# A change to a kernel

A Trainium2 kernel in Tile. Each change is traced through the code before it is run; then its result is given, and at the end why.

## The inputs

From the reference program:

~~~python
D_MODEL = 1024
BATCH = 1
SEQ = 512
DEPTH = 2
HEAD_DIM = 64
ATT_HEADS = 6
CONV_GROUPS = 4
RWKV_HEADS = 6
ATT_W = ATT_HEADS * HEAD_DIM
CONV_W = CONV_GROUPS * HEAD_DIM
RWKV_W = RWKV_HEADS * HEAD_DIM
D_MIX = ATT_W + CONV_W + RWKV_W
DIFF_HALF = HEAD_DIM // 2
CONV_K = 3
DECAY_LORA = 64
ICLR_LORA = 64
GATE_LORA = 128
RWKV_SPLITS = (RWKV_W, RWKV_W, RWKV_W, DECAY_LORA, ICLR_LORA, GATE_LORA)
RWKV_COLS = 3 * RWKV_W + DECAY_LORA + ICLR_LORA + GATE_LORA
N_IN = 3 * ATT_W + 3 * CONV_W + RWKV_COLS
D_FF = 4 * D_MODEL
Q_BLOCK = 128
NORM_EPS = 1e-6
GN_EPS = 64e-5
kernel_name = 'hymba_diffattn_shortconv_rwkv7'
_drawn_inputs = setup_inputs
def setup_inputs(seed: int = 0) -> dict:
    key = jax.random.key(seed)
    ks = iter(jax.random.split(key, 32))
    f32 = jnp.float32
    nrm = lambda shape, scale: jax.random.normal(next(ks), shape, f32) * scale
    uni = lambda shape: jax.random.uniform(next(ks), shape, f32)
    L = DEPTH
    return {
        'x': nrm((BATCH, SEQ, D_MODEL), 1.0),
        'norm_mix_g': 1.0 + nrm((L, D_MODEL), 0.02),
        'w_in': nrm((L, D_MODEL, N_IN), D_MODEL ** -0.5),
        'lam_q1': nrm((L, DIFF_HALF), 0.1),
        'lam_k1': nrm((L, DIFF_HALF), 0.1),
        'lam_q2': nrm((L, DIFF_HALF), 0.1),
        'lam_k2': nrm((L, DIFF_HALF), 0.1),
        'subln_g': 1.0 + nrm((L, HEAD_DIM), 0.02),
        'conv_w': nrm((L, CONV_K, CONV_W), CONV_K ** -0.5),
        'shift_mu': uni((L, RWKV_COLS)),
        'rwkv_w0': -6.0 + 5.0 * uni((L, RWKV_W)),
        'rwkv_w_up': nrm((L, DECAY_LORA, RWKV_W), 0.1 * DECAY_LORA ** -0.5),
        'rwkv_a0': nrm((L, RWKV_W), 0.1),
        'rwkv_a_up': nrm((L, ICLR_LORA, RWKV_W), 0.5 * ICLR_LORA ** -0.5),
        'rwkv_g_up': nrm((L, GATE_LORA, RWKV_W), GATE_LORA ** -0.5),
        'rwkv_k_k': 0.85 + nrm((L, RWKV_W), 0.02),
        'rwkv_k_a': 1.0 + nrm((L, RWKV_W), 0.02),
        'rwkv_r_k': nrm((L, RWKV_HEADS, HEAD_DIM), 0.1),
        'lnx_g': 1.0 + nrm((L, RWKV_W), 0.02),
        'lnx_b': nrm((L, RWKV_W), 0.02),
        'w_out': nrm((L, D_MIX, D_MODEL), D_MIX ** -0.5),
        'norm_mlp_g': 1.0 + nrm((L, D_MODEL), 0.02),
        'w_mlp_up': nrm((L, D_MODEL, D_FF), D_MODEL ** -0.5),
        'w_mlp_down': nrm((L, D_FF, D_MODEL), D_FF ** -0.5),
        'final_norm_g': 1.0 + nrm((D_MODEL,), 0.02),
    }
def setup_inputs(seed=0):
    import zlib
    import numpy as np
    out = dict(_drawn_inputs(seed))
    spreads = {}
    factors = {'lam_q1': 4.0,
     'subln_g': 4.887,
     'rwkv_w_up': 8.0,
     'rwkv_a0': 3.852,
     'rwkv_k_k': 5.642,
     'rwkv_k_a': 6.025,
     'lnx_g': 8.0,
     'lnx_b': 7.828,
     'final_norm_g': 2.87}
    for name, (base, spread) in spreads.items():
        noise = np.random.default_rng([zlib.crc32(name.encode()), seed]).standard_normal(out[name].shape)
        drawn = base * np.exp(spread * noise) if base else spread * noise
        out[name] = __import__('jax').numpy.asarray(drawn.astype(out[name].dtype))
    for name, factor in factors.items():
        out[name] = (out[name] * factor).astype(out[name].dtype)
    return out
~~~

## The kernel

This version passes the check below.

~~~python
import math
from contextlib import ExitStack
import numpy as np
import concourse.bass as bass
import concourse.tile as tile
from concourse import mybir
from concourse._compat import with_exitstack
F32 = mybir.dt.float32
F32R = mybir.dt.float32r
BF16 = mybir.dt.bfloat16
I32 = mybir.dt.int32
AF = mybir.ActivationFunctionType
ALU = mybir.AluOpType
AX = mybir.AxisListType
PSUM = bass.MemoryType.PSUM
L = 2
D = 1024
S = 512
P = 128
NK = D // P
NB = S // P
C = 64
NCH = S // C
HD = 64
ATT_H = 6
EPS = 1e-6
GN_EPS = 64e-5
NG_IN = 26
NG_OUT = 8
NG_UP = 32
NG_DN = 32
K_ORD = (0, 5, 3, 1, 6, 4, 2, 7)
K_EARLY = 6
INV_LAG = 0
ORDER = "R0 A0 C0 R0 R1 A0 R0 A1 C1 R1 R2 A1 R1 A2 O0 O2 R2 A2 O4 O6 R2"
NG = NG_IN + NG_OUT + NG_UP + NG_DN
C_GMIX, C_GMLP, C_SUB, C_CONV, C_MU = 0, 8, 16, 17, 23
C_A0, C_KK, C_KA, C_RK, C_LG, C_LB = 34, 37, 40, 43, 46, 49
N_PRM = 52
K_ID, K_TRI, K_CENT, K_BONE, K_GM, K_LV = 0, 128, 256, 384, 512, 640
K_M16 = K_LV + C
K_CAUS = K_M16 + C
K_BO2 = K_CAUS + 128
N_CST = K_BO2 + 2
def _constants():
    c = np.zeros((P, N_CST), np.float32)
    i = np.arange(P)
    same = (i[:, None] // C) == (i[None, :] // C)
    c[:, K_ID:K_ID + P] = np.eye(P)
    c[:, K_TRI:K_TRI + P] = np.where(same & (i[:, None] <= i[None, :]), -math.exp(-0.5), 0.0)
    c[:, K_CENT:K_CENT + P] = np.eye(P) - np.where(same, 1.0 / HD, 0.0)
    c[:, K_BONE:K_BONE + P] = same
    s = (i % C)[:, None]
    t = np.arange(C)[None, :]
    c[:, K_GM:K_GM + C] = s < t
    c[:, K_GM + C:K_GM + 2 * C] = s <= t
    m = 16
    c[:, K_LV:K_LV + C] = (s // (2 * m) == t // (2 * m)) & ((s // m) % 2 == 0) & ((t // m) % 2 == 1)
    c[:, K_M16:K_M16 + C] = s // m == t // m
    c[:, K_CAUS:K_CAUS + P] = np.where(i[None, :] <= i[:, None], 0.0, -3.0e38)
    c[:, K_BO2] = i < C
    c[:, K_BO2 + 1] = i >= C
    return c
@with_exitstack
def tile_trunk(ctx: ExitStack, tc: tile.TileContext, xT, wts, prm_d, cst_d, lora_d, gup_d, lam_d, fin_d, out):
    nc = tc.nc
    act, dve, pool, pe = nc.scalar, nc.vector, nc.gpsimd, nc.tensor
    cp = ctx.enter_context(tc.tile_pool(name="cp", bufs=1))
    wp = ctx.enter_context(tc.tile_pool(name="wp", bufs=2))
    ps = ctx.enter_context(tc.tile_pool(name="ps", bufs=2, space=PSUM))
    dp = ctx.enter_context(tc.tile_pool(name="dp", bufs=2, space=bass.MemoryType.DRAM))
    def psum(tag, bufs, name):
        return ps.tile([P, 512], F32, tag=tag, bufs=bufs, name=name)
    x = [cp.tile([P, S], F32, tag=f"x{j}", name=f"x{j}") for j in range(NK)]
    xv = xT.rearrange("(j p) s -> j p s", p=P)
    for j in range(NK):
        nc.sync.dma_start(x[j], xv[j])
    prm = [cp.tile([P, N_PRM], F32, tag=f"prm{l}", name=f"prm{l}") for l in range(L)]
    for l in range(L):
        nc.scalar.dma_start(prm[l], prm_d[l])
    cst = cp.tile([P, N_CST], F32, tag="cst", name="cst")
    nc.scalar.dma_start(cst, cst_d)
    fin = cp.tile([P, NK], F32, tag="fin", name="fin")
    nc.scalar.dma_start(fin, fin_d)
    lamr = cp.tile([P, L, 2, 2, 32], F32, tag="lamr", name="lamr")
    nc.scalar.dma_start(lamr.rearrange("p a b c d -> p (a b c d)"),
                        lam_d.unsqueeze(0).to_broadcast([P, L * 128]))
    ident = cst[:, K_ID:K_ID + P]
    tri = cst[:, K_TRI:K_TRI + P]
    cent = cst[:, K_CENT:K_CENT + P]
    bone = cst[:, K_BONE:K_BONE + P]
    gmask = cst[:, K_GM:K_GM + P]
    bo2 = cst[:, K_BO2:K_BO2 + 2]
    ones1 = cp.tile([P, 1], F32, tag="ones1", name="ones1")
    dve.memset(ones1, 1.0)
    idb = cp.tile([P, P], BF16, tag="idb", name="idb")
    dve.tensor_copy(idb, ident)
    causb = cp.tile([P, P], BF16, tag="causb", name="causb")
    dve.tensor_copy(causb, cst[:, K_CAUS:K_CAUS + P])
    drv = []
    for l in range(L):
        d = cp.tile([P, 16], F32, tag=f"drv{l}", name=f"drv{l}")
        dve.tensor_scalar(d[:, 0:11], prm[l][:, C_MU:C_MU + 11], -1.0, 1.0, ALU.mult, ALU.add)
        dve.tensor_scalar(d[:, 11:14], prm[l][:, C_KA:C_KA + 3], -1.0, 1.0, ALU.mult, ALU.add)
        li = 0.8 - 0.6 * math.exp(-0.3 * l)
        dve.tensor_scalar(d[:, 14:15], prm[l][:, C_SUB:C_SUB + 1], 1.0 - li, None, ALU.mult)
        drv.append(d)
    lpr = cp.tile([P, L, 2, 32], F32, tag="lpr", name="lpr")
    dve.tensor_tensor(lpr, lamr[:, :, :, 0, :], lamr[:, :, :, 1, :], ALU.mult)
    lsum = cp.tile([P, L, 2], F32, tag="lsum", name="lsum")
    dve.tensor_reduce(lsum, lpr, AX.X, ALU.add)
    lexp = cp.tile([P, L, 2], F32, tag="lexp", name="lexp")
    nlam = cp.tile([P, L], F32, tag="nlam", name="nlam")
    def lam_exp():
        act.activation(lexp.rearrange("p a b -> p (a b)"), lsum.rearrange("p a b -> p (a b)"), AF.Exp)
        for l in range(L):
            li = 0.8 - 0.6 * math.exp(-0.3 * l)
            dve.tensor_tensor(nlam[:, l:l + 1], lexp[:, l, 1:2], lexp[:, l, 0:1], ALU.subtract)
            dve.tensor_scalar(nlam[:, l:l + 1], nlam[:, l:l + 1], 1.0, -li, ALU.mult, ALU.add)
    WB = 3
    def weights(g, k0=0, k1=NK):
        for a in range(k0, k1, 4):
            n = min(4, k1 - a)
            raw = wp.tile([P, 4, P], F32, tag="raw", bufs=WB, name=f"raw{g}_{a}")
            nc.sync.dma_start(raw[:, :n].rearrange("p k c -> p (k c)"), wts[g, :, a * P:(a + n) * P])
            hi = wp.tile([P, 4, P], F32R, tag="whi", bufs=WB, name=f"whi{g}_{a}")
            lo = wp.tile([P, 4, P], F32R, tag="wlo", bufs=WB, name=f"wlo{g}_{a}")
            act.copy(hi[:, :n], raw[:, :n])
            dve.tensor_tensor(lo[:, :n], raw[:, :n], hi[:, :n].bitcast(F32), ALU.subtract)
            for k in range(n):
                yield hi[:, k], lo[:, k]
    last_mm = []
    def mm3(out_ps, w, acts):
        n = len(acts)
        for k, ((whi, wlo), (ahi, alo)) in enumerate(zip(w, acts)):
            pe.matmul(out_ps, whi, ahi, start=(k == 0), stop=False)
            pe.matmul(out_ps, whi, alo, start=False, stop=False)
            ins = pe.matmul(out_ps, wlo, ahi, start=False, stop=(k == n - 1))
            last_mm.append(ins.ins)
    def rsqrt(y, xin, n, mul, add, mx=None):
        xx = cp.tile([P, 24], F32, tag="rsx", bufs=2, name="rsx")[:, :n]
        t = cp.tile([P, 24], F32, tag="rst", bufs=2, name="rst")[:, :n]
        if mx is None:
            dve.tensor_scalar(xx, xin, mul, add, ALU.mult, ALU.add)
        else:
            dve.tensor_scalar(xx, xin, mx, None, ALU.max)
        dve.tensor_scalar(t.bitcast(I32), xx.bitcast(I32), 1, None, ALU.logical_shift_right)
        dve.tensor_scalar(y.bitcast(I32), t.bitcast(I32), -1, 0x5F3759DF, ALU.mult, ALU.add)
        for _ in range(3):
            dve.tensor_tensor(t, y, y, ALU.mult)
            dve.scalar_tensor_tensor(t, t, -0.5, xx, ALU.mult, ALU.mult)
            dve.scalar_tensor_tensor(y, t, 1.5, y, ALU.add, ALU.mult)
    def act_split(hi, lo, src):
        act.copy(hi, src)
        dve.tensor_tensor(lo, src, hi.bitcast(F32), ALU.subtract)
    nrm = {}
    def norm_tile(j, key):
        sq = wp.tile([P, S], F32, tag="sq", bufs=2, name=f"sq{key}_{j}")
        act.activation(sq, x[j], AF.Square)
        if j == 0:
            acc = wp.tile([P, S], F32, tag="acc", bufs=1, name=f"acc{key}")
            nrm[key] = acc
            pool.tensor_copy(acc, sq)
        else:
            pool.tensor_tensor(nrm[key], nrm[key], sq, ALU.add)
    def norm_stat(key, square=False):
        acc = nrm[key]
        pt = psum("rp", 2, f"pss{key}")
        for b in range(NB):
            pe.matmul(pt[:, b:b + 1], acc[:, b * P:(b + 1) * P], ones1, start=True, stop=True)
        r = cp.tile([P, NB], F32, tag="rr", bufs=2, name=f"rr{key}")
        rsqrt(r, pt[:, :NB], NB, 1.0 / D, EPS)
        if square:
            dve.tensor_tensor(r, r, r, ALU.mult)
        rb = psum("rp", 2, f"prb{key}")
        for b in range(NB):
            pe.matmul(rb[:, b * P:(b + 1) * P], r[:, b:b + 1].to_broadcast([P, P]), ident, start=True, stop=True)
        rs = cp.tile([P, S], F32, tag="rs", bufs=1, name=f"rs{key}")
        act.copy(rs, rb)
        return rs
    def scaled(j, gcol, key):
        hi = cp.tile([P, S], F32R, tag=f"ahi{j}", name=f"ahi{key}_{j}")
        lo = cp.tile([P, S], F32R, tag=f"alo{j}", name=f"alo{key}_{j}")
        act.activation(hi, x[j], AF.Identity, scale=gcol)
        dve.scalar_tensor_tensor(lo, x[j], gcol, hi.bitcast(F32), ALU.mult, ALU.subtract)
        return hi, lo
    def head_stat(prod, key, tag, bufs):
        pt = psum(tag, bufs, f"phs{key}")
        for b in range(NB):
            pe.matmul(pt[:, 2 * b:2 * b + 2], prod[:, b * P:(b + 1) * P], bo2, start=True, stop=True)
        return pt[:, :2 * NB]
    def head_bcast(r, key, tag, bufs):
        rb = psum(tag, bufs, f"phb{key}")
        rw = cp.tile([P, 2 * NB, HD], F32, tag="rw", bufs=2, name=f"rw{key}")
        act.copy(rw, r.unsqueeze(2).to_broadcast([P, 2 * NB, HD]))
        for b in range(NB):
            pe.transpose(rb[:, b * P:(b + 1) * P], rw[:, 2 * b:2 * b + 2].rearrange("p h f -> p (h f)"), ident)
        return rb
    for j in range(NK):
        norm_tile(j, "m0")
    acts = [scaled(j, prm[0][:, C_GMIX + j:C_GMIX + j + 1], "m0") for j in range(NK)]
    for l in range(L):
        pr = prm[l]
        dr = drv[l]
        wbase = l * NG
        key = f"m{l}"
        with ExitStack() as mx:
            mp = mx.enter_context(tc.tile_pool(name=f"mp{l}", bufs=1))
            lor = mp.tile([P, 2, 384], F32, tag="pT", bufs=1, name=f"lor{l}")
            nc.scalar.dma_start(lor, lora_d[l])
            gup = mp.tile([P, 384], F32, tag="gup", name=f"gup{l}")
            nc.scalar.dma_start(gup, gup_d[l])
            rs = None
            def proj(g, name):
                nonlocal rs
                pt = psum("mm", 2, f"pj{l}_{g}")
                mm3(pt, weights(wbase + g), acts)
                if rs is None:
                    rs = norm_stat(key)
                return pt
            def tmp(name, tag="tp", bufs=6):
                return mp.tile([P, S], F32, tag=tag, bufs=bufs, name=f"{name}_{l}")
            def shifted(g, n, out, name):
                pt = proj(g, name)
                p = mp.tile([P, S + 1], F32, tag="pe1", bufs=2, name=f"p{name}_{l}")
                dve.memset(p[:, 0:1], 0.0)
                dve.tensor_tensor(p[:, 1:], pt, rs, ALU.mult)
                d = tmp(f"d{name}")
                act.activation(d, p[:, 1:], AF.Identity, scale=dr[:, n:n + 1])
                dve.scalar_tensor_tensor(out, p[:, :S], pr[:, C_MU + n:C_MU + n + 1], d, ALU.mult, ALU.add)
                return out
            zwa = shifted(24, 9, tmp("zwa"), "wa")
            th = tmp("th")
            act.activation(th[:C], zwa[:C], AF.Tanh)
            dve.memset(th[C:C + 1], 1.0)
            sg = mp.tile([P, NB, 384], F32, tag="sg", name=f"sg{l}")
            for b in range(NB):
                pw = psum("rp", 2, f"pw{l}_{b}")
                pe.matmul(pw[:, :384], th[:C + 1, b * P:(b + 1) * P], lor[:C + 1, 0], start=True, stop=True)
                act.activation(sg[:, b], pw[:, :384], AF.Sigmoid)
            av = []
            for t in range(3):
                pa = psum("rp", 2, f"pa{l}_{t}")
                pe.matmul(pa, lor[C:, 1, t * P:(t + 1) * P], zwa[C:], start=True, stop=True)
                a = mp.tile([P, S], F32, tag="av", bufs=3, name=f"av{l}_{t}")
                act.activation(a, pa, AF.Sigmoid, bias=pr[:, C_A0 + t:C_A0 + t + 1])
                av.append(a)
            zg = shifted(25, 10, tmp("zg"), "g")
            sgd = mp.tile([P, S], F32, tag="sgd", name=f"sgd{l}")
            act.activation(sgd, zg, AF.Sigmoid)
            if l == 0:
                lam_exp()
            mixed = [None] * NK
            def mix_out(j, src):
                hi = cp.tile([P, S], F32R, tag=f"ahi{j}", name=f"mhi{l}_{j}")
                lo = cp.tile([P, S], F32R, tag=f"alo{j}", name=f"mlo{l}_{j}")
                act_split(hi, lo, src)
                mixed[j] = (hi, lo)
            def rwkv_pair(t):
                n = f"{l}_{t}"
                zk = shifted(18 + t, 3 + t, tmp(f"zk{t}"), f"k{t}")
                zr = shifted(15 + t, 0 + t, tmp(f"zr{t}"), f"r{t}")
                zvp = mp.tile([P, C + S], F32, tag="zv", bufs=1, name=f"zv{n}")
                dve.memset(zvp[:, :C], 0.0)
                zv = shifted(21 + t, 6 + t, zvp[:, C:], f"v{t}")
                a = av[t]
                dx = mp.tile([P, NCH, C + 1], F32, tag="dx", name=f"dx{n}")
                di = tmp(f"di{t}")
                pl = psum("rp", 2, f"pl{n}")
                for b in range(NB):
                    pe.matmul(pl[:, b * P:(b + 1) * P], sg[:, b, t * P:(t + 1) * P], tri, start=True, stop=True)
                dve.memset(dx[:, :, 0:1], 1.0)
                act.activation(dx[:, :, 1:], pl.rearrange("p (c s) -> p c s", s=C), AF.Exp)
                act.activation(di, pl, AF.Exp, scale=-1.0)
                dc = mp.tile([P, NCH], F32, tag="dc", bufs=2, name=f"dc{n}")
                pool.tensor_copy(dc, dx[:, :, C])
                sq = tmp(f"ksq{t}")
                kcol = pr[:, C_KK + t:C_KK + t + 1]
                act.activation(sq, zk, AF.Square, scale=kcol)
                st = head_stat(sq, f"k{n}", "rp", 2)
                rk = cp.tile([P, 2 * NB], F32, tag="rk", bufs=2, name=f"rk{n}")
                rsqrt(rk, st, 2 * NB, 1.0, 0.0, mx=1e-24)
                rb = head_bcast(rk, f"k{n}", "rp", 2)
                kkn = tmp(f"kkn{t}")
                dve.scalar_tensor_tensor(kkn, zk, kcol, rb, ALU.mult, ALU.mult)
                t1 = tmp(f"t1{t}")
                act.activation(t1, a, AF.Identity, scale=pr[:, C_KA + t:C_KA + t + 1], bias=dr[:, 11 + t:12 + t])
                k2 = tmp(f"k2{t}")
                pool.tensor_tensor(k2, zk, t1, ALU.mult)
                bb = tmp(f"bb{t}")
                pool.tensor_tensor(bb, kkn, a, ALU.mult)
                pd = tmp(f"pd{t}")
                dve.scalar_tensor_tensor(pd, zr, pr[:, C_RK + t:C_RK + t + 1], k2, ALU.mult, ALU.mult)
                pb = psum("rp", 2, f"pb{n}")
                pe.matmul(pb, bone, pd, start=True, stop=True)
                bon = mp.tile([P, S], F32, tag="bon", bufs=2, name=f"bon{n}")
                dve.tensor_tensor(bon, pb, zv, ALU.mult)
                c3 = lambda ap: ap.rearrange("p (c s) -> p c s", s=C)
                wk = mp.tile([P, NCH, 2, 3, C], F32, tag="wk", bufs=2, name=f"wk{n}")
                bk = mp.tile([P, NCH, 2, C], F32, tag="bk", bufs=1, name=f"bk{n}")
                for h in range(2):
                    r = slice(h * C, (h + 1) * C)
                    dve.scalar_tensor_tensor(wk[r, :, h, 0], c3(kkn)[r], -1.0, dx[r, :, :C], ALU.mult, ALU.mult)
                    pool.tensor_tensor(wk[r, :, h, 2], c3(zr)[r], dx[r, :, 1:], ALU.mult)
                    pool.tensor_tensor(bk[r, :, h], c3(bb)[r], c3(di)[r], ALU.mult)
                    dve.tensor_tensor(bk[r, :, 1 - h], c3(k2)[r], c3(di)[r], ALU.mult)
                vs = mp.tile([P, NCH, 2, HD], F32, tag="vs", bufs=2, name=f"vs{n}")
                pv = psum("rp", 2, f"pv{n}")
                pv2 = psum("rp", 2, f"pw2{n}")
                for b in range(NB):
                    pe.transpose(pv[:, b * P:(b + 1) * P], zvp[:, C + b * P:C + (b + 1) * P], ident)
                    pe.transpose(pv2[:, b * P:(b + 1) * P], zvp[:, b * P:(b + 1) * P], ident)
                q4 = lambda ap: ap.rearrange("p (b h v) -> p b h v", h=2, v=HD)
                dve.tensor_copy(vs[:C, 0::2, 1], q4(pv)[:C, :, 1])
                act.copy(vs[C:, 1::2, 0], q4(pv)[C:, :, 0])
                act.copy(vs[C:, 0::2, 0], q4(pv2)[C:, :, 0])
                dve.tensor_copy(vs[:C, 1:7:2, 1], q4(pv2)[:C, 1:4, 1])
                pv3 = psum("rp", 2, f"pw3{n}")
                pe.transpose(pv3[:C, :P], zvp[:, C + 7 * C:], ident)
                act.copy(vs[:C, 7, 1], pv3[:C, HD:P])
                kb = mp.tile([P, NCH, P], F32, tag="kb", bufs=2, name=f"kb{n}")
                for q in range(2):
                    pk = psum("rp", 2, f"pk{n}_{q}")
                    for i in range(4):
                        pe.transpose(pk[:, i * P:(i + 1) * P],
                                     bk[:, 4 * q + i].rearrange("p a s -> p (a s)"), ident)
                    act.copy(kb[:, 4 * q:4 * q + 4], pk.rearrange("p (c f) -> p c f", f=P))
                nn = mp.tile([P, NCH, C], F32, tag="nn", bufs=1, name=f"nn{n}")
                for q in range(2):
                    for h in range(2):
                        r = slice(h * C, (h + 1) * C)
                        o = slice((1 - h) * C, (2 - h) * C)
                        cs = slice(4 * q, 4 * q + 4)
                        pg = psum("rp", 2, f"pg{n}_{q}_{h}")
                        for i in range(4):
                            c = 4 * q + i
                            pe.matmul(pg[:, i * P:(i + 1) * P], bk[r, c].rearrange("p a s -> p (a s)"),
                                      wk[r, c, h, 0::2], start=True, stop=True)
                        g4 = pg.rearrange("p (c a s) -> p c a s", a=2, s=C)
                        act.copy(nn[r, cs], g4[r, :, 0])
                        dve.tensor_tensor(wk[o, cs, h, 0], g4[o, :, 0],
                                          gmask[o, :C].unsqueeze(1).to_broadcast([C, 4, C]), ALU.mult)
                        dve.tensor_tensor(wk[:, cs, h, 1], g4[:, :, 1],
                                          gmask[:, C:].unsqueeze(1).to_broadcast([P, 4, C]), ALU.mult)
                B = 16
                m16 = cst[:, K_M16:K_M16 + C]
                nm = mp.tile([P, NCH, C], F32, tag="ee", bufs=1, name=f"nm{n}")
                pool.tensor_tensor(nm, nn, m16.unsqueeze(1).to_broadcast([P, NCH, C]), ALU.mult)
                nd = mp.tile([P, NCH, B], F32, tag="nd", bufs=1, name=f"nd{n}")
                dve.tensor_reduce(nd, nm.rearrange("p c (i s) -> p c s i", s=B), AX.X, ALU.add)
                dn = dp.tile([NCH, P, B], F32, tag="dn", bufs=2, name=f"dn{n}")
                nc.sync.dma_start(dn.rearrange("c p s -> p c s"), nd)
                nb = mp.tile([C, B, B], F32, tag="nb", bufs=1, name=f"nb{n}")
                nc.sync.dma_start(nb, dn.rearrange("c (i r) s -> (c i) r s", r=B))
                xb = mp.tile([C, B, B], F32, tag="xb", bufs=1, name=f"xb{n}")
                pool.memset(xb, 0.0)
                pool.memset(xb.rearrange("p r s -> p (r s)")[:, 0::B + 1], 1.0)
                for k in range(B - 1, 0, -1):
                    m = B - k
                    tt = mp.tile([C, B * B // 4], F32, tag="tt", bufs=1, name=f"tt{n}_{k}")
                    t3 = tt[:, :k * m].rearrange("p (r s) -> p r s", s=m)
                    pool.tensor_tensor(t3, nb[:, :k, k:k + 1].to_broadcast([C, k, m]),
                                       xb[:, k:k + 1, k:].to_broadcast([C, k, m]), ALU.mult)
                    pool.tensor_tensor(xb[:, :k, k:], xb[:, :k, k:], t3, ALU.add)
                dm = dp.tile([NCH, P, B], F32, tag="dm", bufs=2, name=f"dm{n}")
                nc.sync.dma_start(dm.rearrange("c (i r) s -> (c i) r s", r=B), xb)
                xd = mp.tile([P, NCH, B], F32, tag="xd", bufs=1, name=f"xd{n}")
                nc.sync.dma_start(xd, dm.rearrange("c p s -> p c s"))
                yield
                x16 = mp.tile([P, NCH, C], F32, tag="x16", bufs=1, name=f"x16_{n}")
                dve.tensor_tensor(x16.rearrange("p c (i s) -> p c i s", s=B),
                                  xd.unsqueeze(2).to_broadcast([P, NCH, C // B, B]),
                                  m16.rearrange("p (i s) -> p i s", s=B).unsqueeze(1).to_broadcast([P, NCH, C // B, B]),
                                  ALU.mult)
                flat = lambda ap: ap.rearrange("p c s -> p (c s)")
                lv = cst[:, K_LV:K_LV + C].unsqueeze(1).to_broadcast([P, NCH, C])
                ee = mp.tile([P, NCH, C], F32, tag="ee", bufs=1, name=f"ee{n}")
                pool.tensor_tensor(ee, nn, lv, ALU.mult)
                yi = mp.tile([P, NCH, C], F32, tag="yi", bufs=1, name=f"yi{n}")
                dve.transpose(flat(yi), flat(x16))
                px = psum("rp", 2, f"px{n}")
                with tc.issue_after(last_mm[-1 - INV_LAG]):
                    for c in range(NCH):
                        for h in range(2):
                            r = slice(h * C, (h + 1) * C)
                            pe.matmul(px[r, c * C:(c + 1) * C], ee[r, c], yi[r, c], start=True, stop=True)
                rt = mp.tile([P, NCH, C], F32, tag="rt", bufs=1, name=f"rt{n}")
                act.copy(rt, c3(px))
                px2 = psum("rp", 2, f"py{n}")
                for c in range(NCH):
                    for h in range(2):
                        r = slice(h * C, (h + 1) * C)
                        pe.matmul(px2[r, c * C:(c + 1) * C], rt[r, c], x16[r, c], start=True, stop=True)
                xi = x16
                dve.tensor_tensor(xi, c3(px2), x16, ALU.add)
                yj = mp.tile([P, NCH, C], F32, tag="yi", bufs=1, name=f"yj{n}")
                dve.transpose(flat(yj), flat(xi))
                px = psum("rp", 2, f"pz{n}")
                H = C // 2
                for c in range(NCH):
                    for h in range(2):
                        u0, u1 = slice(h * C, h * C + H), slice(h * C + H, (h + 1) * C)
                        pe.matmul(px[u1, c * H:(c + 1) * H], nn[u0, c, H:], yj[u0, c, :H], start=True, stop=True)
                rt2 = mp.tile([P, NCH, H], F32, tag="rt", bufs=1, name=f"rt2{n}")
                for h in range(2):
                    u1 = slice(h * C + H, (h + 1) * C)
                    act.copy(rt2[u1], px[u1, :NCH * H].rearrange("p (c s) -> p c s", s=H))
                px2 = psum("rp", 2, f"pzz{n}")
                for c in range(NCH):
                    for h in range(2):
                        u0, u1 = slice(h * C, h * C + H), slice(h * C + H, (h + 1) * C)
                        pe.matmul(px2[u0, c * H:(c + 1) * H], rt2[u1, c], xi[u1, c, H:], start=True, stop=True)
                for h in range(2):
                    u0 = slice(h * C, h * C + H)
                    act.copy(xi[u0, :, H:], px2[u0, :NCH * H].rearrange("p (c s) -> p c s", s=H))
                yield
                py = psum("yy", 1, f"pyy{n}")
                RO = [(slice(0, C), slice(C, P)), (slice(C, P), slice(0, C))]
                for c in range(NCH):
                    pu = psum("rc", 1, f"pu{n}_{c}")
                    for h, (r, o) in enumerate(RO):
                        q = slice(0, P) if c else o
                        pe.matmul(pu[r, 0:C], wk[q, c, h, 0], vs[q, c, h], start=True, stop=True)
                    u = mp.tile([P, HD], F32, tag="u", bufs=2, name=f"u{n}_{c}")
                    dve.tensor_copy(u, pu[:, 0:C])
                    dcol = dc[:, c:c + 1]
                    if 0 < c < NCH - 1:
                        sd = mp.tile([P, HD], F32, tag="sd", bufs=2, name=f"sd{n}_{c}")
                    if c:
                        for h, (r, o) in enumerate(RO):
                            pe.matmul(py[r, c * C:(c + 1) * C], vs[r, c, h], wk[r, c, h, 2], start=True, stop=False)
                            if c < NCH - 1:
                                if h == 0:
                                    dve.tensor_scalar(sd[r], vs[r, c, h], dcol[r], None, ALU.mult)
                                else:
                                    act.activation(sd[r], vs[r, c, h], AF.Identity, scale=dcol[r])
                    for h, (r, o) in enumerate(RO):
                        pe.matmul(pu[r, C:2 * C], xi[r, c], u[r], start=True, stop=True)
                    dve.tensor_copy(vs[:C, c, 0], pu[:C, C:2 * C])
                    act.copy(vs[C:, c, 1], pu[C:, C:2 * C])
                    if c < NCH - 1:
                        for h, (r, o) in enumerate(RO):
                            pe.matmul(pu[r, 2 * C:3 * C], kb[:, c, r], vs[:, c, h], start=True, stop=True)
                        for h, (r, o) in enumerate(RO):
                            if c == 0:
                                dve.tensor_scalar(vs[r, c + 1, h], pu[r, 2 * C:3 * C], dcol[r], None, ALU.mult)
                            else:
                                dve.scalar_tensor_tensor(vs[r, c + 1, h], pu[r, 2 * C:3 * C], dcol[r], sd[r],
                                                         ALU.mult, ALU.add)
                    for h, (r, o) in enumerate(RO):
                        pe.matmul(py[r, c * C:(c + 1) * C], vs[:, c, h], wk[:, c, h, 1], start=(c == 0), stop=True)
                y = tmp(f"y{t}", "ty", 2)
                act.copy(y, py)
                pc = psum("rc", 1, f"pc{n}")
                pe.matmul(pc, cent, y, start=True, stop=True)
                ysq = tmp(f"ysq{t}", "ty", 2)
                act.activation(ysq, pc, AF.Square)
                yc = tmp(f"yc{t}", "mix", 4)
                act.activation(yc, pc, AF.Identity, scale=pr[:, C_LG + t:C_LG + t + 1])
                st = head_stat(ysq, f"y{n}", "rc", 1)
                ry = cp.tile([P, 2 * NB], F32, tag="ry", bufs=2, name=f"ry{n}")
                rsqrt(ry, st, 2 * NB, 1.0 / HD, GN_EPS)
                rb = head_bcast(ry, f"y{n}", "rc", 1)
                dve.tensor_tensor(yc, yc, rb, ALU.mult)
                dve.scalar_tensor_tensor(yc, yc, pr[:, C_LB + t:C_LB + t + 1], bon, ALU.add, ALU.add)
                pgt = psum("rc", 1, f"pgt{n}")
                pe.matmul(pgt, gup[:, t * P:(t + 1) * P], sgd, start=True, stop=True)
                dve.tensor_tensor(yc, yc, pgt, ALU.mult)
                mix_out(5 + t, yc)
            def conv(i):
                pc_ = proj(11 + i, f"c{i}")
                cc = tmp(f"cc{i}", "tc", 2)
                dve.tensor_tensor(cc, pc_, rs, ALU.mult)
                pu_ = proj(13 + i, f"u{i}")
                uu = tmp(f"uu{i}", "tc", 2)
                dve.tensor_tensor(uu, pu_, rs, ALU.mult)
                z = mp.tile([P, S + 2], F32, tag="cz", bufs=1, name=f"cz{l}_{i}")
                dve.memset(z[:, 0:2], 0.0)
                pool.tensor_tensor(z[:, 2:], cc, uu, ALU.mult)
                pb_ = proj(9 + i, f"b{i}")
                bg = tmp(f"bg{i}", "tc", 2)
                dve.tensor_tensor(bg, pb_, rs, ALU.mult)
                tap = lambda j: pr[:, C_CONV + 2 * j + i:C_CONV + 2 * j + i + 1]
                y0 = tmp(f"cy{i}", "mix", 4)
                act.activation(y0, z[:, 0:S], AF.Identity, scale=tap(0))
                dve.scalar_tensor_tensor(y0, z[:, 1:S + 1], tap(1), y0, ALU.mult, ALU.add)
                dve.scalar_tensor_tensor(y0, z[:, 2:S + 2], tap(2), y0, ALU.mult, ALU.add)
                pool.tensor_tensor(y0, y0, bg, ALU.mult)
                mix_out(3 + i, y0)
            def att_pair(t):
                n = f"{l}_{t}"
                pq = proj(t, f"q{t}")
                q = mp.tile([P, S], F32, tag="q", bufs=1, name=f"q{n}")
                dve.scalar_tensor_tensor(q, pq, 32 ** -0.5, rs, ALU.mult, ALU.mult)
                pk = proj(3 + t, f"kk{t}")
                k = mp.tile([P, S], F32, tag="k", bufs=1, name=f"k{n}")
                dve.tensor_tensor(k, pk, rs, ALU.mult)
                pv = proj(6 + t, f"vv{t}")
                vf = tmp(f"vf{t}", "ta", 2)
                dve.tensor_tensor(vf, pv, rs, ALU.mult)
                v = mp.tile([P, NB, P], F32, tag="v", bufs=1, name=f"v{n}")
                pt = psum("at", 2, f"pvt{n}")
                for b in range(NB):
                    pe.transpose(pt[:, b * P:(b + 1) * P], vf[:, b * P:(b + 1) * P], ident)
                act.copy(v, pt.rearrange("p (b f) -> p b f", f=P))
                yield
                osq = tmp(f"osq{t}", "ta", 2)
                os_ = tmp(f"os{t}", "ta", 2)
                koff = (0, 4, 7, 9)
                for h in range(2):
                    pT = mp.tile([P, 10, P], F32, tag="pT", bufs=1, name=f"pT{n}_{h}")
                    for b in range(NB):
                        nk = (b + 1) * P
                        pp = []
                        sm = mp.tile([P, 4], F32, tag="sm4", bufs=4, name=f"sm{n}_{h}_{b}")
                        for e in range(2):
                            r = slice(h * C + e * 32, h * C + e * 32 + 32)
                            sc = psum("at", 2, f"sc{n}_{h}_{b}_{e}")
                            pe.matmul(sc[:, :nk], q[r, b * P:(b + 1) * P], k[r, :nk], start=True, stop=False)
                            pe.matmul(sc[:, b * P:nk], idb, causb, start=False, stop=True)
                            mxx = mp.tile([P, 1], F32, tag="mx", bufs=4, name=f"mx{n}_{h}_{b}_{e}")
                            dve.tensor_reduce(mxx, sc[:, :nk], AX.X, ALU.max, negate=True)
                            p_ = mp.tile([P, S], F32, tag="pp", bufs=3, name=f"pp{n}_{h}_{b}_{e}")
                            act.activation(p_[:, :nk], sc[:, :nk], AF.Exp, bias=mxx, accum_out=sm[:, e:e + 1])
                            pp.append(p_)
                        dve.reciprocal(sm[:, 2:4], sm[:, 0:2])
                        dve.tensor_tensor(sm[:, 3:4], sm[:, 3:4], nlam[:, l:l + 1], ALU.mult)
                        dve.tensor_scalar(pp[0][:, :nk], pp[0][:, :nk], sm[:, 2:3], None, ALU.mult)
                        dve.scalar_tensor_tensor(pp[0][:, :nk], pp[1][:, :nk], sm[:, 3:4], pp[0][:, :nk],
                                                 ALU.mult, ALU.add)
                        ptt = psum("at", 2, f"ptt{n}_{h}_{b}")
                        for kk in range(b + 1):
                            pe.transpose(ptt[:, kk * P:(kk + 1) * P], pp[0][:, kk * P:(kk + 1) * P], ident)
                        for kk in range(b + 1):
                            act.copy(pT[:, koff[kk] + b - kk], ptt[:, kk * P:(kk + 1) * P])
                    po = psum("at", 2, f"po{n}_{h}")
                    r = slice(h * C, (h + 1) * C)
                    for kk in range(NB):
                        pe.matmul(po[r, kk * P:], v[:, kk, r],
                                  pT[:, koff[kk]:koff[kk] + NB - kk].rearrange("p b q -> p (b q)"),
                                  start=(kk == 0), stop=(kk == NB - 1))
                    act.activation(osq[r], po[r], AF.Square)
                    act.activation(os_[r], po[r], AF.Identity, scale=dr[r, 14:15])
                st = head_stat(osq, f"o{n}", "at", 2)
                ro = cp.tile([P, 2 * NB], F32, tag="ro", bufs=2, name=f"ro{n}")
                rsqrt(ro, st, 2 * NB, 1.0 / HD, EPS)
                rb = head_bcast(ro, f"o{n}", "at", 2)
                om = tmp(f"om{t}", "mix", 4)
                dve.tensor_tensor(om, os_, rb, ALU.mult)
                mix_out(t, om)
            def out_proj(k0, k1, js):
                for j in js:
                    pt = psum("mm", 2, f"po{l}_{j}_{k0}")
                    mm3(pt, weights(wbase + NG_IN + j, k0, k1), [mixed[k] for k in K_ORD[k0:k1]])
                    dve.tensor_tensor(x[j], pt, x[j], ALU.add)
                    if k1 == NK:
                        norm_tile(j, f"f{l}")
            rw, at = [rwkv_pair(t) for t in range(3)], [att_pair(t) for t in range(3)]
            for step in ORDER.split():
                n = int(step[1:])
                if step[0] == "R":
                    next(rw[n], None)
                elif step[0] == "A":
                    next(at[n], None)
                elif step[0] == "C":
                    conv(n)
                elif step[0] == "O":
                    out_proj(0, K_EARLY, range(n, n + 2))
            out_proj(K_EARLY, NK, range(NK))
        key = f"f{l}"
        acts = [scaled(j, pr[:, C_GMLP + j:C_GMLP + j + 1], key) for j in range(NK)]
        with ExitStack() as mx:
            fp = mx.enter_context(tc.tile_pool(name=f"fp{l}", bufs=1))
            RING = 10
            mids = {}
            rs2 = None
            def up(i):
                pt = psum("mm", 2, f"up{l}_{i}")
                mm3(pt, weights(wbase + NG_IN + NG_OUT + i), acts)
                r = fp.tile([P, S], F32, tag="r", bufs=2, name=f"r{l}_{i}")
                act.activation(r, pt, AF.Relu)
                m = fp.tile([P, S], F32, tag="m", bufs=2, name=f"m{l}_{i}")
                dve.tensor_tensor(m, pt, r, ALU.mult)
                hi = fp.tile([P, S], F32R, tag="mh", bufs=RING, name=f"mh{l}_{i}")
                lo = fp.tile([P, S], F32R, tag="ml", bufs=RING, name=f"ml{l}_{i}")
                act.copy(hi, m)
                pool.tensor_tensor(lo, m, hi.bitcast(F32), ALU.subtract)
                mids[i] = (hi, lo)
            done = 0
            for g in range(4):
                while done < min(32, 8 * g + RING):
                    up(done)
                    done += 1
                    if rs2 is None:
                        rs2 = norm_stat(key, square=True)
                for j in range(NK):
                    pt = psum("mm", 2, f"dn{l}_{g}_{j}")
                    mm3(pt, weights(wbase + NG_IN + NG_OUT + NG_UP + 8 * g + j), [mids[8 * g + k] for k in range(8)])
                    dd = fp.tile([P, S], F32, tag="dd", bufs=3, name=f"dd{l}_{g}_{j}")
                    dve.tensor_tensor(dd, pt, rs2, ALU.mult)
                    (dve if g == 3 else pool).tensor_tensor(x[j], x[j], dd, ALU.add)
                    if g == 3:
                        norm_tile(j, f"m{l + 1}")
        if l + 1 < L:
            acts = [scaled(j, prm[l + 1][:, C_GMIX + j:C_GMIX + j + 1], f"m{l + 1}") for j in range(NK)]
    rs = norm_stat(f"m{L}")
    ov = out.rearrange("(j p) s -> j p s", p=P)
    for j in range(NK):
        o = wp.tile([P, S], F32, tag="sq", bufs=2, name=f"ob{j}")
        dve.scalar_tensor_tensor(o, x[j], fin[:, j:j + 1], rs, ALU.mult, ALU.mult)
        nc.sync.dma_start(ov[j], o)
def _cols(v):
    return np.ascontiguousarray(v.reshape(-1, P).T)
def _layout(inputs):
    a = {k: np.asarray(v) for k, v in inputs.items()}
    xT = np.ascontiguousarray(a["x"].reshape(S, D).T)
    def groups(w):
        k, n = w.shape
        return w.reshape(k // P, P, n // P, P).transpose(2, 1, 0, 3)
    w = np.empty((L * NG, P, NK, P), np.float32)
    for l in range(L):
        b = l * NG
        w[b:b + NG_IN] = groups(a["w_in"][l])
        b += NG_IN
        w[b:b + NG_OUT] = groups(a["w_out"][l])[:, :, K_ORD]
        b += NG_OUT
        w[b:b + NG_UP] = groups(a["w_mlp_up"][l])
        b += NG_UP
        for g in range(4):
            w[b + 8 * g:b + 8 * g + 8] = groups(a["w_mlp_down"][l][g * D:(g + 1) * D])
    prm = np.zeros((L, P, N_PRM), np.float32)
    lora = np.zeros((L, P, 2, 384), np.float32)
    for l in range(L):
        prm[l, :, C_GMIX:C_GMIX + 8] = _cols(a["norm_mix_g"][l])
        prm[l, :, C_GMLP:C_GMLP + 8] = _cols(a["norm_mlp_g"][l])
        prm[l, :, C_SUB] = np.tile(a["subln_g"][l], 2)
        for j in range(3):
            prm[l, :, C_CONV + 2 * j:C_CONV + 2 * j + 2] = _cols(a["conv_w"][l, j])
        prm[l, :, C_MU:C_MU + 11] = _cols(a["shift_mu"][l])
        for c, name in ((C_A0, "rwkv_a0"), (C_KK, "rwkv_k_k"), (C_KA, "rwkv_k_a"), (C_LG, "lnx_g"), (C_LB, "lnx_b")):
            prm[l, :, c:c + 3] = _cols(a[name][l])
        prm[l, :, C_RK:C_RK + 3] = _cols(a["rwkv_r_k"][l].reshape(-1))
        lora[l, :64, 0] = a["rwkv_w_up"][l]
        lora[l, 64, 0] = a["rwkv_w0"][l]
        lora[l, 64:, 1] = a["rwkv_a_up"][l]
    lam = np.stack([np.stack([np.stack([a["lam_q1"][l], a["lam_k1"][l]]),
                              np.stack([a["lam_q2"][l], a["lam_k2"][l]])]) for l in range(L)]).reshape(-1)
    return {
        "xT": xT,
        "wts": w.reshape(L * NG, P, NK * P),
        "prm": prm,
        "cst": _constants(),
        "lora": lora,
        "gup": np.ascontiguousarray(a["rwkv_g_up"]),
        "lam": np.ascontiguousarray(lam),
        "fin": _cols(a["final_norm_g"]),
    }
def kernel(**inputs):
    import concourse.bacc as _bacc
    from concourse.bass_utils import run_bass_kernel_spmd as _run
    arrays = _layout(inputs)
    nc = _bacc.Bacc("TRN2", target_bir_lowering=False, num_devices=1, dynamic_dma_scratch_size=1024)
    args = [nc.dram_tensor(n, a.shape, mybir.dt.from_np(a.dtype), kind="ExternalInput").ap() for n, a in arrays.items()]
    args.append(nc.dram_tensor("outT", (D, S), F32, kind="ExternalOutput").ap())
    with tile.TileContext(nc) as tc:
        tile_trunk(tc, *args)
    r = _run(nc, [arrays], core_ids=[0])
    got = r.results[0]["outT"]
    return np.ascontiguousarray(got.T).reshape(1, S, D)
~~~

## The check

Each version is built for the chip and then run in the instruction-level simulator with its race detector on. The run must end, and the outputs must be finite and agree with the reference within bounds. A version can fail by a data race, a semaphore race, a deadlock, NaN or inf, wrong values, a read of memory that it has not written, or a refusal by the build. The simulator fills memory that was never written with NaN and refuses most reads of bytes that still belong to an earlier tile. Tile gives a tile its slot at its first write; tiles of one tag take their slots in the order in which the code first writes them, while other ready work may be reordered; a deadlock over slots is found when the kernel is built.

## Change 1, to the kernel above

~~~diff
--- before.py
+++ after.py
@@ -32,7 +32,7 @@
 K_ORD = (0, 5, 3, 1, 6, 4, 2, 7)
 K_EARLY = 6
 INV_LAG = 0
-ORDER = "R0 A0 C0 R0 R1 A0 R0 A1 C1 R1 R2 A1 R1 A2 O0 O2 R2 A2 O4 O6 R2"
+ORDER = "R0 A0 C0 R0*2 R1 A0*8 R0*5 A1 C1 R1*2 R2 A1*8 R1*5 A2 O0 O1 O2 O3 R2*7 A2*8 O4 O5 O6 O7"
 NG = NG_IN + NG_OUT + NG_UP + NG_DN
 C_GMIX, C_GMLP, C_SUB, C_CONV, C_MU = 0, 8, 16, 17, 23
 C_A0, C_KK, C_KA, C_RK, C_LG, C_LB = 34, 37, 40, 43, 46, 49
@@ -304,27 +304,6 @@
                     pool.tensor_tensor(wk[r, :, h, 2], c3(zr)[r], dx[r, :, 1:], ALU.mult)
                     pool.tensor_tensor(bk[r, :, h], c3(bb)[r], c3(di)[r], ALU.mult)
                     dve.tensor_tensor(bk[r, :, 1 - h], c3(k2)[r], c3(di)[r], ALU.mult)
-                vs = mp.tile([P, NCH, 2, HD], F32, tag="vs", bufs=2, name=f"vs{n}")
-                pv = psum("rp", 2, f"pv{n}")
-                pv2 = psum("rp", 2, f"pw2{n}")
-                for b in range(NB):
-                    pe.transpose(pv[:, b * P:(b + 1) * P], zvp[:, C + b * P:C + (b + 1) * P], ident)
-                    pe.transpose(pv2[:, b * P:(b + 1) * P], zvp[:, b * P:(b + 1) * P], ident)
-                q4 = lambda ap: ap.rearrange("p (b h v) -> p b h v", h=2, v=HD)
-                dve.tensor_copy(vs[:C, 0::2, 1], q4(pv)[:C, :, 1])
-                act.copy(vs[C:, 1::2, 0], q4(pv)[C:, :, 0])
-                act.copy(vs[C:, 0::2, 0], q4(pv2)[C:, :, 0])
-                dve.tensor_copy(vs[:C, 1:7:2, 1], q4(pv2)[:C, 1:4, 1])
-                pv3 = psum("rp", 2, f"pw3{n}")
-                pe.transpose(pv3[:C, :P], zvp[:, C + 7 * C:], ident)
-                act.copy(vs[:C, 7, 1], pv3[:C, HD:P])
-                kb = mp.tile([P, NCH, P], F32, tag="kb", bufs=2, name=f"kb{n}")
-                for q in range(2):
-                    pk = psum("rp", 2, f"pk{n}_{q}")
-                    for i in range(4):
-                        pe.transpose(pk[:, i * P:(i + 1) * P],
-                                     bk[:, 4 * q + i].rearrange("p a s -> p (a s)"), ident)
-                    act.copy(kb[:, 4 * q:4 * q + 4], pk.rearrange("p (c f) -> p c f", f=P))
                 nn = mp.tile([P, NCH, C], F32, tag="nn", bufs=1, name=f"nn{n}")
                 for q in range(2):
                     for h in range(2):
@@ -367,7 +346,7 @@
                 xd = mp.tile([P, NCH, B], F32, tag="xd", bufs=1, name=f"xd{n}")
                 nc.sync.dma_start(xd, dm.rearrange("c p s -> p c s"))
                 yield
-                x16 = mp.tile([P, NCH, C], F32, tag="x16", bufs=1, name=f"x16_{n}")
+                x16 = mp.tile([P, NCH, C], F32, tag="x16", bufs=2, name=f"x16_{n}")
                 dve.tensor_tensor(x16.rearrange("p c (i s) -> p c i s", s=B),
                                   xd.unsqueeze(2).to_broadcast([P, NCH, C // B, B]),
                                   m16.rearrange("p (i s) -> p i s", s=B).unsqueeze(1).to_broadcast([P, NCH, C // B, B]),
@@ -414,6 +393,28 @@
                     u0 = slice(h * C, h * C + H)
                     act.copy(xi[u0, :, H:], px2[u0, :NCH * H].rearrange("p (c s) -> p c s", s=H))
                 yield
+                vs = mp.tile([P, NCH, 2, HD], F32, tag="vs", bufs=1, name=f"vs{n}")
+                pv = psum("rp", 2, f"pv{n}")
+                pv2 = psum("rp", 2, f"pw2{n}")
+                for b in range(NB):
+                    pe.transpose(pv[:, b * P:(b + 1) * P], zvp[:, C + b * P:C + (b + 1) * P], ident)
+                    pe.transpose(pv2[:, b * P:(b + 1) * P], zvp[:, b * P:(b + 1) * P], ident)
+                q4 = lambda ap: ap.rearrange("p (b h v) -> p b h v", h=2, v=HD)
+                dve.tensor_copy(vs[:C, 0::2, 1], q4(pv)[:C, :, 1])
+                act.copy(vs[C:, 1::2, 0], q4(pv)[C:, :, 0])
+                act.copy(vs[C:, 0::2, 0], q4(pv2)[C:, :, 0])
+                dve.tensor_copy(vs[:C, 1:7:2, 1], q4(pv2)[:C, 1:4, 1])
+                pv3 = psum("rp", 2, f"pw3{n}")
+                pe.transpose(pv3[:C, :P], zvp[:, C + 7 * C:], ident)
+                act.copy(vs[:C, 7, 1], pv3[:C, HD:P])
+                kb = mp.tile([P, NCH, P], F32, tag="kb", bufs=1, name=f"kb{n}")
+                for q in range(2):
+                    pk = psum("rp", 2, f"pk{n}_{q}")
+                    for i in range(4):
+                        pe.transpose(pk[:, i * P:(i + 1) * P],
+                                     bk[:, 4 * q + i].rearrange("p a s -> p (a s)"), ident)
+                    act.copy(kb[:, 4 * q:4 * q + 4], pk.rearrange("p (c f) -> p c f", f=P))
+                yield
                 py = psum("yy", 1, f"pyy{n}")
                 RO = [(slice(0, C), slice(C, P)), (slice(C, P), slice(0, C))]
                 for c in range(NCH):
@@ -449,6 +450,8 @@
                                                          ALU.mult, ALU.add)
                     for h, (r, o) in enumerate(RO):
                         pe.matmul(py[r, c * C:(c + 1) * C], vs[:, c, h], wk[:, c, h, 1], start=(c == 0), stop=True)
+                    if c % 2:
+                        yield
                 y = tmp(f"y{t}", "ty", 2)
                 act.copy(y, py)
                 pc = psum("rc", 1, f"pc{n}")
@@ -520,7 +523,7 @@
                             pe.matmul(sc[:, b * P:nk], idb, causb, start=False, stop=True)
                             mxx = mp.tile([P, 1], F32, tag="mx", bufs=4, name=f"mx{n}_{h}_{b}_{e}")
                             dve.tensor_reduce(mxx, sc[:, :nk], AX.X, ALU.max, negate=True)
-                            p_ = mp.tile([P, S], F32, tag="pp", bufs=3, name=f"pp{n}_{h}_{b}_{e}")
+                            p_ = mp.tile([P, S], F32, tag="pp", bufs=2, name=f"pp{n}_{h}_{b}_{e}")
                             act.activation(p_[:, :nk], sc[:, :nk], AF.Exp, bias=mxx, accum_out=sm[:, e:e + 1])
                             pp.append(p_)
                         dve.reciprocal(sm[:, 2:4], sm[:, 0:2])
@@ -533,6 +536,8 @@
                             pe.transpose(ptt[:, kk * P:(kk + 1) * P], pp[0][:, kk * P:(kk + 1) * P], ident)
                         for kk in range(b + 1):
                             act.copy(pT[:, koff[kk] + b - kk], ptt[:, kk * P:(kk + 1) * P])
+                        if b < NB - 1:
+                            yield
                     po = psum("at", 2, f"po{n}_{h}")
                     r = slice(h * C, (h + 1) * C)
                     for kk in range(NB):
@@ -541,6 +546,8 @@
                                   start=(kk == 0), stop=(kk == NB - 1))
                     act.activation(osq[r], po[r], AF.Square)
                     act.activation(os_[r], po[r], AF.Identity, scale=dr[r, 14:15])
+                    if h == 0:
+                        yield
                 st = head_stat(osq, f"o{n}", "at", 2)
                 ro = cp.tile([P, 2 * NB], F32, tag="ro", bufs=2, name=f"ro{n}")
                 rsqrt(ro, st, 2 * NB, 1.0 / HD, EPS)
@@ -557,15 +564,16 @@
                         norm_tile(j, f"f{l}")
             rw, at = [rwkv_pair(t) for t in range(3)], [att_pair(t) for t in range(3)]
             for step in ORDER.split():
-                n = int(step[1:])
-                if step[0] == "R":
-                    next(rw[n], None)
-                elif step[0] == "A":
-                    next(at[n], None)
-                elif step[0] == "C":
-                    conv(n)
-                elif step[0] == "O":
-                    out_proj(0, K_EARLY, range(n, n + 2))
+                n = int(step[1])
+                for _ in range(int(step[3:] or 1)):
+                    if step[0] == "R":
+                        next(rw[n], None)
+                    elif step[0] == "A":
+                        next(at[n], None)
+                    elif step[0] == "C":
+                        conv(n)
+                    elif step[0] == "O":
+                        out_proj(0, K_EARLY, range(n, n + 1))
             out_proj(K_EARLY, NK, range(NK))
         key = f"f{l}"
         acts = [scaled(j, pr[:, C_GMLP + j:C_GMLP + j + 1], key) for j in range(NK)]
~~~

### Trace

1. The diff, hunk by hunk.
 - `ORDER`: repeat counts are added and the O steps are listed singly.
 - First `rwkv_pair` hunk: the `vs`/`pv`/`pv2`/`pv3`/`kb`/`pk` block leaves segment 1.
 - Tag `x16`: bufs 1→2.
 - The block returns after the inverse with `vs` and `kb` at bufs=1, followed by a new `yield`. It touches PSUM tag `rp`.
 - Scan: `if c % 2: yield`.
 - Attention: tag `pp` 3→2, with a yield after b=0,1,2 and another after h=0.
 - Step loop: parses `step[1]` and `step[3:] or 1`; each O step covers one j.

2. Parser and trip counts. "R0" gives `step[3:]` = "" and so 1; "R0*2" gives n=0 and count 2. `rwkv_pair` yields after `xd`, after `xi`, after `kb`, and at c=1,3,5,7. That is 7 yields and 8 segments. R0 receives 1+2+5=8, R1 receives 1+2+5=8 and R2 receives 1+7=8. Attention yields once after `v`, 3+1 times for h=0 and 3 times for h=1: 8 yields, 9 segments. Each A receives 1+8=9. Every generator runs to its `mix_out`, so no tail is lost.

3. Are all `mixed` entries present when O0 runs? `K_ORD[:6]` is 0,5,3,1,6,4. A0*8 sets 0, R0*5 sets 5, C0 sets 3, A1*8 sets 1, R1*5 sets 6 and C1 sets 4, all before O0. The last call needs 2 and 7, set by A2*8 and R2*7. O0 to O7 cover each j once, the same set as the earlier pairs of two. No `None` is unpacked and no partial sum is missing or doubled.

4. Moved block: who owns `zvp` and `bk` when it reads them? Both tags have one slot. For pair 0 the transposes of `zvp[:, C + b * P:...]` and `bk[:, 4 * q + i]` fall in segment 3, inside `R0*2`. Pair 1 first writes `zv` and `bk` in R1's first segment, the next step. For pair 1, `R1*2` precedes `R2`. For pair 2 nothing follows within the layer. The reads precede the next tile's first write in program order, so the old tiles are still live. The code between does not write `bk` or `zvp`: segment 2 writes only `x16`, `ee`, `yi`, `rt` and `px*`.

5. Names and first reads. `vs` and `kb` are first read in the scan, after segment 3. `vs` is filled as before: [:C, even, 1], [C:, odd, 0], [C:, even, 0], [:C, 1/3/5, 1] and [:C, 7, 1]. At c=0 the scan reads `vs[o, 0, h]`, i.e. [C:,0,0] and [:C,0,1]; both are written. The other halves come from `pu` before the full-partition reads. `c3`, `xi`, `dc` and `bon` are generator locals and survive the yields, and loop variable `q` is rebound before each use.

6. `vs` and `kb` at one slot. `vs1` and `kb1` are written in `R1*2`, and pair 0's last reads are in the scan of `R0*5`, which comes earlier. `vs2` comes in `R2*7`, after `R1*5`. Does pair 0's scan wait on anything behind it? Its inputs `wk0`, `kb0`, `x16_0` and `dc0` are all produced earlier. Pair 1's segment 1 in between takes the second slot of `wk`, `dc` and `bon`. Pair 2's `wk2` and `bon2` need slot 0; `R0*5` finishes both uses first.

7. A longer slot chain is possible: `mix_out(0)` writes tag `ahi0`, whose slot still belongs to `acts[0]`, read by every projection up to A2's first segment. Tag `mix` has 4 slots. Its first-write order is C0's `y0`, om0, yc0, C1's `y0`, then om1 and yc1. The first four stay held until `acts` is released, so om1 and yc1 wait. Can R2's and A2's projections run without them?
 - R2 segment 1 needs `zv1` and `bk1` freed. That now depends on segment 3 of pair 1, which needs `vs0` and `kb0` freed. Those need only the scan of pair 0, ahead of yc0. No member of `mix` is in that chain.
 - `bon2` needs the read of `bon0` into yc0, which is the third `mix` tile and has a slot.
 - A2 segment 1 needs `q`, `k` and `v` from A1. Those are freed by A1's score and `po` matmuls, before om1. `vf2` needs one of two `ta` slots; os1 keeps one, and osq1 is released by `head_stat`. `pvt2` needs one `at` bank; the broadcast `rb` of om1 holds only one of two.
 The projections therefore complete, `acts` is freed, the four `mix_out` copies run, and om1 and yc1 follow. No cycle forms.

8. PSUM. Tag counts stay mm 2, rp 2, at 2, yy 1, rc 1, which is 8 banks. In segment 3, `pv` and `pv2` take both rp banks. `pv3` waits for the copies out of `pv`, and these depend only on `vs`'s slot. `pk` follows the same way. Pair 1's vs copies wait for `vs0`, which is freed by a scan that uses rc and yy only, with no rp. `head_bcast` in the tail uses rc too. `py` is held over the scan yields, but the scan segments sit in one `R0*5` run and no one else uses yy. Start flags and quadrants of `py` are unchanged.

9. `pp` at two slots. In b=1, `pp[0]` needs a slot of b=0. `pp[1]` of b=0 frees after `scalar_tensor_tensor`, `pp[0]` after the transposes into `ptt`. `ptt` of b=0 precedes `sc` of b=1 in tag `at`, and it needs only a bank that an Exp has freed. The last trip, b=3, is the same with 4 transposes. Nothing waits backwards. The attention yields run inside one A*8 run, so `pT`, `osq` and `os_` see no foreign tile.

10. `issue_after(last_mm[-1])`. For R0 it is C0's last product, for R1 C1's, and for R2 O3's. O3 needs mixed 0,5,3,1,6,4 and an mm bank, none from pair 2. The NoSync edge points backwards in the code. The Tensor queue order it asks for is satisfiable.

11. `x16` at two slots: the scan's `xi` is that tile and is read up to c=7. Pair 1 writes its own after `R0*5` anyway. Space per partition: `kb` −4096, `vs` −4096, `pp` −2048, `x16` +2048; the net is lower. Operands of the moved block keep engines and memories: transposes write PSUM, Vector and Scalar read it, and no pool op touches it, as the Trainium skill's PSUM page requires.

12. Weighing. Arithmetic is unchanged and only the order moves. The riskiest access is the late read of single-slot `zvp` and `bk` in segment 3, closed by `R0*2` standing before `R1` and `R1*2` before `R2`. The next is the `mix`/`ahi` chain, closed by step 7. The forecast is a run that ends with matching values.

Verdict before the run: it passes the check (chance of passing: 93 in 100).

### Result

The version passed the check.

## Why change 1 passed

A near version deadlocked:

~~~text
DeadlockException: Deadlock detected!
Tile zv0_1_1042 (needed by I-1043, InstMemset from kernel.py::264) is waiting for a slot of tag 'zv' of pool 'mp0' (bufs=1); all of that tag's slots are held by zv0_0_414.
Tile xb0_2_2296 (needed by I-2297, InstMemset from kernel.py::335) is waiting for a slot of tag 'xb' of pool 'mp0' (bufs=1); all of that tag's slots are held by xb0_1_1193.
Tile mhi0_3_866 (needed by I-868, InstTensorCopy from kernel.py::154) is waiting for a slot of tag 'ahi3' of pool 'cp' (bufs=1); all of that tag's slots are held by ahim0_3_149.
[cut]
~~~

From that version to this one:

~~~diff
--- before.py
+++ after.py
@@ -33,5 +33,5 @@
 K_EARLY = 6
 INV_LAG = 0
-ORDER = "R0 A0 C0 R0 R1 A0*8 R0*6 A1 C1 R1 R2 A1*8 R1*6 A2 O0 O1 O2 O3 R2*7 A2*8 O4 O5 O6 O7"
+ORDER = "R0 A0 C0 R0*2 R1 A0*8 R0*5 A1 C1 R1*2 R2 A1*8 R1*5 A2 O0 O1 O2 O3 R2*7 A2*8 O4 O5 O6 O7"
 NG = NG_IN + NG_OUT + NG_UP + NG_DN
 C_GMIX, C_GMLP, C_SUB, C_CONV, C_MU = 0, 8, 16, 17, 23
@@ -415,4 +415,5 @@
                                      bk[:, 4 * q + i].rearrange("p a s -> p (a s)"), ident)
                     act.copy(kb[:, 4 * q:4 * q + 4], pk.rearrange("p (c f) -> p c f", f=P))
+                yield
                 py = psum("yy", 1, f"pyy{n}")
                 RO = [(slice(0, C), slice(C, P)), (slice(C, P), slice(0, C))]
~~~

The weakest place is the late read of the single-slot tiles `zvp` and `bk`. The moved block reads them in `pe.transpose(pv[...], zvp[...], ident)` and in the `pk` transposes. The new `yield` after `kb` ends segment 3 there, and `R0*2 R1` runs that segment before pair 1 first writes `zv` and `bk`. `R1*2 R2` does the same for pair 2.

The near version had no such `yield` and ran `C0 R0 R1`. The block then sat in pair 0's third segment, inside `R0*6`, behind R1's first segment. Its message names this: `zv0_1` waits for the one slot of `zv`, held by `zv0_0`.

A likely closing of the cycle, which the message does not print, is the `rp` tag. `pv` of pair 0 comes after `pb` and `pg` of pair 1 there. `pb` of pair 1 is released only by `bon`, which reads the new `zv`, and `pg` needs the new `bk`. The `xb` and `ahi3` lines are likely work stuck behind it, since `acts` is held until the remaining projections finish.

The deciding rule follows from what "The check" says about slots and from the message: in a single-slot tag, a tile's last readers must be able to run without the next tile of its tag.

The trace in hindsight. The forecast was right. Step 4 decided it: "The reads precede the next tile's first write in program order", with `R0*2` before `R1` and `R1*2` before `R2`. The recount agrees: 8 segments and 8 calls per R generator, 9 and 9 per A generator, 8 PSUM banks, and 4096 + 4096 + 2048 bytes saved against 2048 added. The pass settles for the build and simulator the `mix`/`ahi` chain of step 7, the `rp` order of step 8 and the two `pp` slots of step 9. It settles nothing for a chip, which was not run.

To carry over. When a block that reads single-slot tiles is moved later in an interleaved generator, count the yields against the schedule string and check that the block runs before the next generator first writes those tags. Check also that its PSUM tiles do not queue behind tiles that need the freed slots.
